# A change to a kernel

A Trainium2 kernel in Tile. Each change is traced through the code before it is run; then its result is given, and at the end why.

## The inputs

From the reference program:

~~~python
D_MODEL = 1024
BATCH = 1
SEQ = 256
DEPTH = 1
GDN_HEADS = 8
GDN_DK = 128
GDN_DV = 128
GDN_CONV = 4
CHUNK = 64
SC_WIDTH = D_MODEL
SC_CONV = 3
D_FF_RAW = (8 * D_MODEL + 2) // 3
D_FF = (D_FF_RAW + 255) // 256 * 256
EPS = 1e-6
N_MOD = 6
QK_W = GDN_HEADS * GDN_DK
V_W = GDN_HEADS * GDN_DV
QKV_W = 2 * QK_W + V_W
Q_OFF = 0
K_OFF = Q_OFF + QK_W
V_OFF = K_OFF + QK_W
Z_OFF = V_OFF + V_W
A_OFF = Z_OFF + V_W
BETA_OFF = A_OFF + GDN_HEADS
SCB_OFF = BETA_OFF + GDN_HEADS
SCC_OFF = SCB_OFF + SC_WIDTH
SCX_OFF = SCC_OFF + SC_WIDTH
GA_OFF = SCX_OFF + SC_WIDTH
GB_OFF = GA_OFF + D_MODEL
IN_COLS = GB_OFF + D_MODEL
DEPTH_2 = 2
N_MIXERS = 2
N_GLA = (DEPTH_2 + 1) // 2
N_MLA = DEPTH_2 // 2
GLA_HEADS = 4
GLA_DK = D_MODEL // 2 // GLA_HEADS
GLA_DV = D_MODEL // GLA_HEADS
GLA_GATE_RANK = 16
GLA_TAU = 16.0
GLA_CHUNK = 64
MLA_HEADS = 8
MLA_NOPE = 128
MLA_ROPE = 64
MLA_VDIM = 128
MLA_Q_RANK = 384
MLA_KV_RANK = 256
ROPE_THETA = 10000.0
Q_BLOCK = 128
def setup_inputs(seed=0):
    out = dict(first_inputs(seed))
    for name, value in second_inputs(seed + 1).items():
        if name != "x":
            out[name + "_2"] = value
    return out
def setup_inputs(seed=0):
    import zlib
    import numpy as np
    out = dict(_drawn_inputs(seed))
    spreads = {}
    factors = {'norm1_w': 5.473,
     'gdn_norm_w': 8.0,
     'norm2_w': 8.0,
     'norm_mix_2': 2.739,
     'norm_ffn_2': 3.241,
     'gla_g_out_2': 5.718,
     'mla_g_q_2': 8.0,
     'mla_g_kv_2': 8.0,
     'final_norm_2': 2.864}
    for name, (base, spread) in spreads.items():
        noise = np.random.default_rng([zlib.crc32(name.encode()), seed]).standard_normal(out[name].shape)
        drawn = base * np.exp(spread * noise) if base else spread * noise
        out[name] = jnp.asarray(drawn.astype(out[name].dtype))
    for name, factor in factors.items():
        out[name] = (out[name] * factor).astype(out[name].dtype)
    return out
~~~

## The kernel

This version passes the check below. Parts that the changes do not touch are left out, as marked.

~~~python
from contextlib import ExitStack
import numpy as np
import concourse.bass as bass
import concourse.tile as tile
from concourse import mybir
F32 = mybir.dt.float32
F32R = mybir.dt.float32r
I32 = mybir.dt.int32
AF = mybir.ActivationFunctionType
ALU = mybir.AluOpType
AX = mybir.AxisListType
LOW = 0
P = 128
T = 256
D = 1024
KC = 8
FF = 2816
EPS = 1e-6
NEG = -1.0e30
_CONST = {}
_PARAM = {}
def _const_blocks():
    i = np.arange(P)
    c64 = i % 64
    same = (i[:, None] // 64) == (i[None, :] // 64)
    s = np.arange(64)
    blocks = {}
    blocks["ident"] = np.eye(P)
    blocks["tri"] = (same & (i[:, None] <= i[None, :])).astype(np.float64)
    blocks["blk"] = same.astype(np.float64)
    blocks["strict"] = np.where(c64[:, None] > s[None, :], 0.0, NEG)
    blocks["incl_t"] = np.where(c64[:, None] <= s[None, :], 0.0, NEG)
    for m in (1, 2, 4, 8, 16, 32):
        blocks[f"M{m}"] = (
            ((c64[:, None] // (2 * m)) == (s[None, :] // (2 * m)))
            & ((c64[:, None] % (2 * m)) >= m)
            & ((s[None, :] % (2 * m)) < m)
        ).astype(np.float64)
    for m in (32, 16, 8, 4, 2, 1):
# ... lines 40 to 43 left out
        ).astype(np.float64)
    blocks["G0"] = (c64[:, None] == s[None, :]).astype(np.float64)
    caus = np.where(i[:, None] >= i[None, :], 0.0, NEG)
    blocks["caus"] = np.concatenate([caus, np.zeros((P, P)), caus], axis=1)
    sel = np.zeros((P, 4))
    for j in range(4):
        sel[32 * j, j] = 1.0
    blocks["sel"] = sel
    blocks["reset"] = np.broadcast_to((np.arange(T) % 64 != 0).astype(np.float64), (P, T))
    inv = 10000.0 ** (-np.arange(0, 64, 2, dtype=np.float64) / 64.0)
    blocks["invf"] = np.tile(inv, 4)[:, None]
    blocks["sgn"] = np.tile(np.repeat([-1.0, 1.0], 32), 2)[:, None]
    return blocks
def _pack(blocks, table):
    off = 0
    arrs = []
    for k, a in blocks.items():
        a = np.asarray(a)
        table[k] = (off, a.shape[1])
        off += a.shape[1]
        arrs.append(a.astype(np.float32, copy=False))
    return np.ascontiguousarray(np.concatenate(arrs, axis=1))
def _cols(v):
    return np.asarray(v).reshape(-1, P).T
def _wt(w, cols=256):
    k, f = w.shape
    return np.ascontiguousarray(
        w.reshape(k // P, P, f // cols, cols).transpose(2, 1, 0, 3)
    ).reshape(f // cols, P, (k // P) * cols)
def _wb(w, blocks=2):
    k, f = w.shape
    n = f // (blocks * P)
    return np.ascontiguousarray(
        w.reshape(k // P, P, n, blocks, P).transpose(2, 1, 3, 0, 4)
    ).reshape(n, P, blocks * k)
def _lay(a):
    o = {}
    o["xT"] = np.ascontiguousarray(a["x"][0].T.reshape(KC, P, T).transpose(1, 0, 2)).reshape(P, KC * T)
    ada = np.concatenate([a["w_ada"][0], a["w_ada_f"], a["ada_w_2"][0], a["ada_w_2"][1]], axis=1)
    o["wada"] = np.ascontiguousarray(
        ada.reshape(4, 2, P, 40, 512).transpose(3, 0, 2, 1, 4)
    ).reshape(160, P, 1024)
    w = a["w_in"][0]
    o["win"] = _wb(np.concatenate([
        w[:, 1024:1536], w[:, 0:512], w[:, 2048:2560],
        w[:, 1536:2048], w[:, 512:1024], w[:, 2560:3072],
# ... lines 90 to 95 left out
    fi = [a["w_ffn_in"][0], a["ffn_w_in_2"][0], a["ffn_w_in_2"][1]]
# ... lines 97 to 147 left out
def _kernel(tc, A, dbg=None):
    nc = tc.nc
    ctx = ExitStack()
    with ctx:
        _body(ctx, tc, nc, A, dbg or {})
def _body(ctx, tc, nc, A, dbg):
    pool = lambda name, bufs, **k: ctx.enter_context(tc.tile_pool(name=name, bufs=bufs, **k))
    const = pool("const", 1)
# ... lines 156 to 161 left out
    sml = pool("sml", 1)
    ps_mm = pool("psmm", 3, space=bass.MemoryType.PSUM)
    ps_ax = pool("psax", 4, space=bass.MemoryType.PSUM)
    ps_ad = pool("psad", 1, space=bass.MemoryType.PSUM)
    con = const.tile([P, sum(v[1] for v in _CONST.values())], F32, name="con")
    par = const.tile([P, sum(v[1] for v in _PARAM.values())], F32, name="par")
    def C(name, a=0, b=None):
        o, w = _CONST[name]
        return con[:, o + a:o + (w if b is None else b)]
    def R(name, a=0, b=None):
        o, w = _PARAM[name]
        return par[:, o + a:o + (w if b is None else b)]
    uid = [0]
    def nm(s):
        uid[0] += 1
        return f"{s}_{uid[0]}"
    def U(name, dt=F32):
        return unit.tile([P, 1024], dt, tag="unit", name=nm(name))
    def aux(name="aux"):
        return ps_ax.tile([P, 512], F32, tag="aux", name=nm(name))
    def mmb(name="mm"):
        return ps_mm.tile([P, 512], F32, tag="mm", name=nm(name))
    def t512(name):
        return tmp.tile([P, 512], F32, tag="t512", name=nm(name))
    def t256(name):
        return tmp.tile([P, T], F32, tag="t256", name=nm(name), bufs=4)
    def v3(ap, n):
        return ap.rearrange("p (a b) -> p a b", a=n)
    def flat(t):
        return t.rearrange("p a b -> p (a b)")
    vec, act, pe, gp = nc.vector, nc.scalar, nc.tensor, nc.gpsimd
    def bc(ap, n):
        return ap.unsqueeze(2).to_broadcast([ap.shape[0], ap.shape[1], n])
    def bm(ap, n):
        return ap.unsqueeze(1).to_broadcast([ap.shape[0], n, ap.shape[1]])
    def dump(name, ap):
        if name in dbg:
            nc.sync.dma_start(out=dbg[name], in_=ap)
    class Pair:
        def __init__(self, name, n):
            self.hi = [U(name + "h", F32R) for _ in range((n + 3) // 4)]
            self.lo = [U(name + "l", F32R) for _ in range((n + 3) // 4)]
        def __getitem__(self, i):
            return (self.hi, self.lo)[i]
        @staticmethod
        def at(u, c, n=1):
            return u[c // 4][:, (c % 4) * 256:(c % 4 + n) * 256]
        def split(self, c, n, src):
            h, l = self.at(self.hi, c, n), self.at(self.lo, c, n)
            act.copy(out=h, in_=src)
            vec.tensor_tensor(out=l, in0=src, in1=h.bitcast(F32), op=ALU.subtract)
    at = Pair.at
    nc.sync.dma_start(out=par, in_=A["par"])
    ones = const.tile([P, P], F32, name="ones")
    vec.memset(ones, 1.0)
    eps = const.tile([P, 1], F32, name="eps")
    vec.memset(eps, EPS)
    epsq = const.tile([P, 1], F32, name="epsq")
    vec.memset(epsq, 128.0 * EPS * EPS)
    wq = const.tile([P, P], F32, name="wq")
    vec.memset(wq, 128.0 * 128.0 * EPS)
    cact = const.tile([P, 16], F32, name="cact")
    act.activation(out=cact, in_=R("c"), func=AF.Silu)
    crep = const.tile([P, 16, 32], F32, name="crep")
    vec.tensor_copy(out=crep, in_=bc(cact, 32))
    mods = const.tile([P, 160], F32, name="mods")
    scl = const.tile([P, 56], F32, name="scl")
    x = const.tile([P, KC, T], F32, name="x")
    ident = C("ident")
    def load(src):
        cols = src.shape[1]
        raw = wraw.tile([P, 2048], F32, tag="raw", name=nm("raw"))
        nc.sync.dma_start(out=raw[:, :cols], in_=src)
        return raw
    def parts(raw, a, b):
        n = b - a
        hi = whi_p.tile([P, 1024], F32R, tag="whi", name=nm("whi"))
        act.copy(out=hi[:, :n], in_=raw[:, a:b])
        lo = wlo_p.tile([P, 1024], F32R, tag="wlo", name=nm("wlo"))
        vec.tensor_tensor(out=lo[:, :n], in0=raw[:, a:b], in1=hi[:, :n].bitcast(F32), op=ALU.subtract)
        return hi, lo
    WX = ((0, 0), (1, 0), (0, 1))
    XW = ((0, 0), (0, 1), (1, 0))
    def mm3(out, a, b, ks, fa, fb, first=True, last=True, order=WX):
        n = 3 * len(ks)
        i = 0
        for pa, pb in order:
            for k in ks:
                pe.matmul(out=out, lhsT=fa(a[pa], k), rhs=fb(b[pb], k),
                          start=(first and i == 0), stop=(last and i == n - 1))
                i += 1
    ada = {"cg": 4, "piece": 0, "mode": None, "ps": None, "acc": None, "due": 0.0}
    SC = {0: [(0, 8, "n1", 0)], 2: [(8, 32, "n2", 0)], 3: [(16, 56, "nf", 0)],
          4: [(24, 72, "nmix", 0)], 6: [(32, 96, "nffn", 0)],
          7: [(40, 120, "nmix", 8)], 9: [(48, 144, "nffn", 8)]}
    def ada_finish(g, ps):
        row = sml.tile([P, 512], F32, tag="adarow", name=nm("adarow"))
        act.copy(out=row, in_=ps)
        cp = aux("adac")
        for b in range(4):
            pe.matmul(out=cp[:, 4 * b:4 * b + 4], lhsT=row[:, b * P:(b + 1) * P], rhs=C("sel"),
                      start=True, stop=True)
        vec.tensor_tensor(
            out=v3(mods[:, g * 16:(g + 1) * 16], 4),
            in0=cp[:, 0:16].rearrange("p (b j) -> p j b", b=4),
            in1=v3(R("bada", g * 16, g * 16 + 16), 4), op=ALU.add)
        for so, mo, w, wo in SC.get(g, ()):
            vec.scalar_tensor_tensor(out=scl[:, so:so + 8], in0=mods[:, mo:mo + 8], scalar=1.0,
                                     in1=R(w, wo, wo + 8), op0=ALU.add, op1=ALU.mult)
    def ada_piece(mode):
        s = ada
        cg, pc = s["cg"], s["piece"]
        if cg >= 40:
            return
        j = cg % 4
        if pc == 0:
            s["mode"] = mode
            if j == 0:
                s["ps"] = ps_ad.tile([P, 512], F32, tag="ada", name=nm("adap"))
            if mode == "dve":
                s["acc"] = sml.tile([P, 512], F32, tag="adaacc", name=nm("adaacc"))
        ps, acc = s["ps"], s["acc"]
        rows = ps[32 * j:32 * j + 32, :]
        w = U("ada")
        nc.sync.dma_start(out=w, in_=A["wada"][4 * cg + pc])
        cb = 0 if cg < 16 else 8
        for kk in range(2):
            k = 2 * pc + kk
            wk = w[:, kk * 512:(kk + 1) * 512]
            if s["mode"] == "pe":
                pe.matmul(out=rows, lhsT=crep[:, cb + k, :], rhs=wk, start=(k == 0), stop=(k == KC - 1))
            else:
                sc = cact[:, cb + k:cb + k + 1]
                if k == 0:
                    vec.tensor_scalar(out=acc, in0=wk, scalar1=sc, scalar2=None, op0=ALU.mult)
                else:
                    vec.scalar_tensor_tensor(out=acc, in0=wk, scalar=sc, in1=acc, op0=ALU.mult, op1=ALU.add)
        if pc == 3:
            if s["mode"] == "dve":
                pe.matmul(out=rows, lhsT=ones[:, 0:32], rhs=acc, start=True, stop=True)
            if j == 3:
                ada_finish(cg // 4, ps)
            s["cg"], s["piece"] = cg + 1, 0
        else:
            s["piece"] = pc + 1
    def ada_low(mode):
        p = tc.cur_priority
        tc.cur_priority = p + LOW
        ada_piece(mode)
        tc.cur_priority = p
    def ada_run(mode, rate, until=40):
        if ada["cg"] >= until:
            return
        ada["due"] += rate
        while ada["due"] >= 1.0 and ada["cg"] < until:
            ada["due"] -= 1.0
            ada_low(mode)
    def ada_all(until, mode="pe"):
        while ada["cg"] < until:
            ada_piece(mode)
    bgs = {"mode": "pe", "rate": 0.0, "until": 40}
    def bg(w=1.0):
        ada_run(bgs["mode"], bgs["rate"] * w, bgs["until"])
    def bg_set(mode, rate, until):
        bgs.update(mode=mode, rate=rate, until=until)
    def rsqrt_cols(ps, scale, bias):
        n = ps.shape[1]
        v, y, a = (sml.tile([P, 8], F32, tag=f"rq{i}", name=nm("rq"), bufs=2)[:, 0:n] for i in range(3))
        vec.tensor_scalar(out=v, in0=ps, scalar1=scale, scalar2=bias, op0=ALU.mult, op1=ALU.add)
        vec.tensor_scalar(out=y.bitcast(I32), in0=v.bitcast(I32), scalar1=-0.5, scalar2=1597463007.0, op0=ALU.mult, op1=ALU.add)
        for _ in range(3):
            vec.tensor_tensor(out=a, in0=v, in1=y, op=ALU.mult)
            vec.scalar_tensor_tensor(out=a, in0=a, scalar=-0.5, in1=y, op0=ALU.mult, op1=ALU.mult)
            vec.scalar_tensor_tensor(out=y, in0=a, scalar=1.5, in1=y, op0=ALU.add, op1=ALU.mult)
        return y, v
    def rows(y):
        n = y.shape[1]
        d = t512("diag")
        vec.tensor_tensor(out=v3(d[:, 0:n * P], n), in0=bc(y, P), in1=bm(ident, n), op=ALU.mult)
        ps = aux("rows")
        pe.matmul(out=ps[:, 0:n * P], lhsT=ones, rhs=d[:, 0:n * P], start=True, stop=True)
        return ps[:, 0:n * P]
    class Ssq:
        def __init__(self):
            self.n = 0
            self.parts = []
        def add(self, blk):
            self.n += 1
            if self.n == 1:
                self.acc = sml.tile([P, T], F32, tag="ssacc", name=nm("ssacc"), bufs=2)
                act.activation(out=self.acc, in_=blk, func=AF.Square)
                self.parts = [self.acc]
                return
            sq = t256("sq")
            act.activation(out=sq, in_=blk, func=AF.Square)
            if self.n < KC:
                vec.tensor_tensor(out=self.acc, in0=self.acc, in1=sq, op=ALU.add)
            else:
                self.parts.append(sq)
        def rstd(self):
            ps = aux("ssq")
            for b in range(2):
                for i, s in enumerate(self.parts):
                    pe.matmul(out=ps[:, b:b + 1], lhsT=s[:, b * P:(b + 1) * P], rhs=ones[:, 0:1],
                              start=(i == 0), stop=(i == len(self.parts) - 1))
            return rows(rsqrt_cols(ps[:, 0:2], 1.0 / D, EPS)[0])
    def modulated(rstd, so, sh):
        X = Pair("x", KC)
        ts = []
        tt = [U("hn"), U("hn")]
        for c in range(KC):
            t = at(tt, c)
            vec.scalar_tensor_tensor(out=t, in0=x[:, c], scalar=scl[:, so + c:so + c + 1], in1=rstd,
                                     op0=ALU.mult, op1=ALU.mult)
            act.activation(out=at(X.hi, c), in_=t, func=AF.Identity, bias=mods[:, sh + c:sh + c + 1], scale=1.0)
            ts.append(t)
        for c in range(KC):
            vec.scalar_tensor_tensor(out=at(X.lo, c), in0=ts[c], scalar=mods[:, sh + c:sh + c + 1],
                                     in1=at(X.hi, c).bitcast(F32), op0=ALU.add, op1=ALU.subtract)
        return X
    def full(X):
        hf = [U("hf"), U("hf")]
        for u in range(2):
            vec.tensor_tensor(out=hf[u], in0=X.hi[u].bitcast(F32), in1=X.lo[u].bitcast(F32), op=ALU.add)
        return hf
    blk = lambda w, k: w[:, k * P:(k + 1) * P]
    def tile_fm(src, X):
        raw = load(src)
        ps = mmb()
        for j in range(2):
            W = parts(raw, j * 1024, (j + 1) * 1024)
            mm3(ps[:, j * 256:(j + 1) * 256], W, X, range(KC), blk, at)
        return ps
    def gemm(src, n, X, evac, t0=0):
        for t in range(n):
            evac(t, tile_fm(src[t0 + t], X))
            bg()
            yield
    def gemm_tok(src, n, X, evac, t0=0):
        for t in range(n):
            raw = load(src[t0 + t])
            ps = [mmb(), mmb()]
            for kh in range(2):
                W = parts(raw, kh * 1024, (kh + 1) * 1024)
# ... lines 406 to 411 left out
            yield
    def drain(g):
        for _ in g:
            pass
    def weave(*gens):
        live = [[g, r, 0.0] for g, r in gens]
        while live:
            for e in list(live):
                e[2] += e[1]
                while e[2] >= 1.0:
                    e[2] -= 1.0
                    if next(e[0], "end") == "end":
                        live.remove(e)
                        break
    def chain(*gs):
        for g in gs:
            yield from g
    def resid_block(g, ssq, c, ps):
        vec.scalar_tensor_tensor(out=x[:, c], in0=ps, scalar=g[:, c:c + 1], in1=x[:, c], op0=ALU.mult, op1=ALU.add)
        ssq.add(x[:, c])
    def residual(g, ssq):
        def evac(t, ps):
            for j in range(2):
                resid_block(g, ssq, 2 * t + j, ps[:, j * 256:(j + 1) * 256])
        return evac
    def ffn(n, so, sh, ssq_in, g):
        X = modulated(ssq_in.rstd(), so, sh)
        H = Pair("f", 22)
        cur = [None]
        def evac(t, ps):
            s = t256("fs")
            act.activation(out=s, in_=ps[:, 0:256], func=AF.Silu)
            if t % 2 == 0:
                cur[0] = t512("fg")
            vec.tensor_tensor(out=cur[0][:, (t % 2) * 256:(t % 2) * 256 + 256], in0=s, in1=ps[:, 256:512], op=ALU.mult)
            if t % 2 == 1:
                H.split(t - 1, 2, cur[0])
        drain(gemm(A[f"fi{n}"], 22, X, evac))
        ssq = Ssq()
        for pr in range(4):
            for j in range(2):
                c = 2 * pr + j
                ps = mmb()
                raw = load(A[f"fo{n}"][c])
                for q in range(2):
                    mm3(ps[:, 0:256], parts(raw, q * 1024, (q + 1) * 1024), H, range(8), blk,
                        lambda h, k: at(h, 8 * q + k), first=(q == 0), last=False)
                if j == 0:
                    rest = load(A[f"fp{n}"][pr])
                mm3(ps[:, 0:256], parts(rest, j * 768, (j + 1) * 768), H, range(6), blk,
                    lambda h, k: at(h, 16 + k), first=False)
                bg(1.4)
                resid_block(g, ssq, c, ps[:, 0:256])
        return ssq
    def padded():
        pad = pad_p.tile([P, 2, 260], F32, tag="pad", name=nm("pad"))
        gp.memset(pad[:, :, 0:4], 0.0)
        return pad
    def taps(pad, width, wname, blk0):
        y = t512("cy")
        for j in range(2):
            yj = y[:, j * 256:(j + 1) * 256]
            w = [R(wname, (blk0 + j) * width + i, (blk0 + j) * width + i + 1) for i in range(width)]
            act.mul(yj, pad[:, j, 4:260], w[width - 1])
            for i in range(width - 1):
                o = 4 - (width - 1) + i
                vec.scalar_tensor_tensor(out=yj, in0=pad[:, j, o:o + 256], scalar=w[i], in1=yj,
                                         op0=ALU.mult, op1=ALU.add)
        return y
    def gdn_block(ssq):
        X = modulated(ssq.rstd(), 0, 0)
        kqv = {}
        def ev_qkv(t, ps):
            g, kind, pr = t // 6, (t % 6) // 2, t % 2
            if pr == 0:
                kqv[g, kind] = U("kqv")
            pad = padded()
            act.copy(out=pad[:, :, 4:260], in_=v3(ps, 2))
            y = taps(pad, 4, "gcw", 2 * t)
            act.activation(out=kqv[g, kind][:, pr * 512:(pr + 1) * 512], in_=y, func=AF.Silu)
        G0 = gemm(A["win"], 6, X, ev_qkv)
        next(G0)
        hf = full(X)
        wab = sml.tile([P, 128], F32, tag="wab", name="wab")
        nc.sync.dma_start(out=wab, in_=A["wab"])
        aps = aux("ab")
        for b in range(2):
            for k in range(KC):
                pe.matmul(out=aps[:, b * 16:(b + 1) * 16], lhsT=at(hf, k)[:, b * P:(b + 1) * P],
                          rhs=wab[:, k * 16:(k + 1) * 16], start=(k == 0), stop=(k == KC - 1))
        next(G0)
        s16 = lambda n: sml.tile([P, 16], F32, tag=n, name=nm(n))
        abv = aps[:, 0:32].rearrange("p (b q g i) -> p q g b i", b=2, q=2, g=2)
        z, beta, e, s_, s2, p_, g = (s16(f"g{i}") for i in range(7))
        ea = sml.tile([P, 8], F32, tag="ea", name="ea")
# ... lines 507 to 511 left out
        vec.tensor_scalar(out=beta, in0=beta, scalar1=1.0, scalar2=None, op0=ALU.add)
        vec.reciprocal(out=beta, in_=beta)
        act.activation(out=e, in_=z, func=AF.Abs)
        act.activation(out=e, in_=e, func=AF.Exp, scale=-1.0)
        vec.tensor_scalar(out=s_, in0=e, scalar1=2.0, scalar2=None, op0=ALU.add)
        vec.reciprocal(out=s_, in_=s_)
        vec.tensor_tensor(out=s_, in0=s_, in1=e, op=ALU.mult)
        vec.tensor_tensor(out=s2, in0=s_, in1=s_, op=ALU.mult)
        vec.tensor_scalar(out=p_, in0=s2, scalar1=1.0 / 17.0, scalar2=None, op0=ALU.mult)
        for d in (15, 13, 11, 9, 7, 5, 3):
            vec.scalar_tensor_tensor(out=p_, in0=p_, scalar=1.0 / d, in1=s2, op0=ALU.add, op1=ALU.mult)
        vec.scalar_tensor_tensor(out=p_, in0=p_, scalar=1.0, in1=s_, op0=ALU.add, op1=ALU.mult)
        vec.tensor_scalar(out=z, in0=z, scalar1=0.0, scalar2=None, op0=ALU.max)
        vec.scalar_tensor_tensor(out=z, in0=p_, scalar=2.0, in1=z, op0=ALU.mult, op1=ALU.add)
# ... lines 526 to 532 left out
        gcl = sml.tile([P, 32], F32, tag="gcl", name="gcl")
# ... lines 534 to 536 left out
        vec.tensor_tensor(out=skd, in0=gcl[:, 16:32], in1=gc, op=ALU.subtract)
        act.activation(out=skd, in_=skd, func=AF.Exp)
        act.activation(out=skb, in_=gc, func=AF.Exp)
        vec.tensor_tensor(out=skb, in0=skb, in1=beta, op=ALU.mult)
        next(G0)
        def decays(gg):
# ... lines 543 to 559 left out
            egl = sml.tile([P, 16], F32, tag=f"egl{gg}", name=f"egl{gg}")
# ... lines 561 to 567 left out
        def delta(gg):
# ... lines 569 to 581 left out
            tn = lambda i: sml.tile([P, 8], F32, tag=f"kn{gg}_{i}", name=nm("kn"))
# ... lines 583 to 608 left out
            LQ = U("LQ")
            L, QK = v3(LQ[:, 0:512], 8), v3(LQ[:, 512:1024], 8)
# ... lines 611 to 624 left out
            T_, TT = TTt[:, 0:512], TTt[:, 512:1024]
            Lm, BT = LBt[:, 0:512], LBt[:, 512:1024]
            vec.tensor_tensor(out=v3(Lm, 8), in0=L, in1=bm(C("M1"), 8), op=ALU.mult)
            vec.tensor_tensor(out=v3(T_, 8), in0=bm(C("G0"), 8), in1=v3(Lm, 8), op=ALU.subtract)
# ... lines 629 to 649 left out
            TT = v3(TT, 8)
# ... lines 651 to 659 left out
            SV = U("SV")
# ... lines 661 to 700 left out
        def ev_z(t, ps):
            if t % 2 == 0:
                zs.append(U("zs"))
            act.activation(out=zs[-1][:, (t % 2) * 512:(t % 2) * 512 + 512], in_=ps, func=AF.Silu)
# ... lines 705 to 710 left out
                act.copy(out=gcs, in_=tile_fm(A["win"][12 + t], X))
# ... lines 712 to 714 left out
                vec.tensor_tensor(out=pad[:, :, 4:260], in0=v3(tile_fm(A["win"][16 + t], X), 2), in1=v3(gcs, 2), op=ALU.mult)
# ... lines 716 to 718 left out
                vec.tensor_tensor(out=y, in0=y, in1=tile_fm(A["win"][20 + t], X), op=ALU.mult)
# ... lines 720 to 722 left out
        def yb():
            for t in range(4):
                th = t512("th")
                act.activation(out=th, in_=tile_fm(A["win"][24 + t], X), func=AF.Tanh, scale=0.5)
                bg()
                yield
                if t % 2 == 0:
                    mb.append(U("mb"))
                vec.scalar_tensor_tensor(out=mb[-1][:, (t % 2) * 512:(t % 2) * 512 + 512], in0=th, scalar=1.0,
                                         in1=tile_fm(A["wsc"][t], SCp[0]), op0=ALU.add, op1=ALU.mult)
                bg()
                yield
# ... lines 735 to 737 left out
        O = Pair("o", KC)
# ... lines 739 to 757 left out
        M = Pair("m", KC)
        for t in range(4):
            th = t512("th")
            act.activation(out=th, in_=tile_fm(A["win"][32 + t], X), func=AF.Tanh, scale=0.5)
# ... lines 762 to 764 left out
            M.split(2 * t, 2, th)
            bg()
        g1 = sml.tile([P, 8], F32, tag="g1h", name="g1h")
        vec.tensor_scalar(out=g1, in0=mods[:, 16:24], scalar1=0.5, scalar2=None, op0=ALU.mult)
        ssq = Ssq()
        drain(gemm(A["wo"], 4, M, residual(g1, ssq)))
        return ssq
    def gla_block(ssq, so, sh, gate):
        X = modulated(ssq.rstd(), so, sh)
        q_, k_ = U("gq"), U("gk")
        def ev_qk(t, ps):
            if t < 2:
                act.mul(q_[:, t * 512:(t + 1) * 512], ps, 128.0 ** -0.5)
            else:
                act.copy(out=k_[:, (t - 2) * 512:(t - 1) * 512], in_=ps)
        Gq = gemm(A["gin"], 4, X, ev_qk)
        next(Gq)
        hf = full(X)
        wl = sml.tile([P, 128], F32, tag="wab", name="wglr")
        nc.sync.dma_start(out=wl, in_=A["glr"])
        wg = tmp.tile([16, 512], F32, tag="t512", name="wgate")
        nc.sync.dma_start(out=wg, in_=A["ggate"])
        ps = aux("glr")
        for k in range(KC):
            pe.matmul(out=ps[0:16, 0:256], lhsT=wl[:, k * 16:(k + 1) * 16], rhs=at(hf, k), start=(k == 0), stop=(k == KC - 1))
        gl = tmp.tile([16, 256], F32, tag="t256", name="glrs", bufs=4)
# ... lines 791 to 804 left out
        vec.scalar_tensor_tensor(out=la, in0=z, scalar=0.0, in1=la, op0=ALU.min, op1=ALU.subtract)
# ... lines 806 to 808 left out
        ITAU = 1.0 / 16.0
# ... lines 810 to 813 left out
        def ev_v(t, ps):
            for bb in range(2):
                act.copy(out=vt[bb][:, t * 256:(t + 1) * 256], in_=ps[bb][:, 0:256])
        def ev_r(t, ps):
            act.activation(out=ro[t // 2][:, (t % 2) * 512:(t % 2) * 512 + 512], in_=ps, func=AF.Silu)
        AT = t512("gAT")
# ... lines 820 to 847 left out
                    vec.tensor_tensor(out=v3(AT, 8), in0=v3(ps, 8), in1=bm(C("G0"), 8), op=ALU.mult)
# ... lines 849 to 887 left out
        vec.tensor_tensor(out=q_, in0=q_, in1=eb, op=ALU.mult)
# ... lines 889 to 904 left out
        O = Pair("go", KC)
# ... lines 906 to 923 left out
            vec.tensor_tensor(out=v3(oh, 2), in0=v3(oh, 2), in1=bm(grs[h], 2), op=ALU.mult)
            O.split(2 * h, 2, oh)
        ssq = Ssq()
        drain(gemm(A["gout"], 4, O, residual(gate, ssq)))
        return ssq
    def rope_tables(cosR, sinS):
        pi_ = tmp.tile([P, T], I32, tag="t256", name="posi", bufs=4)
        nc.sync.dma_start(out=pi_, in_=A["pos"].to_broadcast([P, T]))
        ang = t256("ang")
        vec.tensor_copy(out=ang, in_=pi_)
        vec.tensor_scalar(out=ang, in0=ang, scalar1=C("invf"), scalar2=None, op0=ALU.mult)
        two_pi = 2.0 * np.pi
        parts = []
        rem = two_pi
        for bits in (11, 11, 11, 24):
            sc = 2.0 ** (bits - 1 - np.floor(np.log2(rem)))
            v = np.floor(rem * sc) / sc
            parts.append(float(v))
            rem -= v
        for magic in (1.5 * 2.0 ** 35, 1.5 * 2.0 ** 23):
            kf = t256("kf")
            vec.tensor_scalar(out=kf, in0=ang, scalar1=1.0 / two_pi, scalar2=None, op0=ALU.mult)
            vec.tensor_scalar(out=kf, in0=kf, scalar1=magic, scalar2=None, op0=ALU.add)
            vec.tensor_scalar(out=kf, in0=kf, scalar1=magic, scalar2=None, op0=ALU.subtract)
            for c in parts:
                vec.scalar_tensor_tensor(out=ang, in0=kf, scalar=-c, in1=ang, op0=ALU.mult, op1=ALU.add)
        fold, red = t256("fold"), t256("red")
        vec.tensor_scalar(out=fold, in0=ang, scalar1=-1.0, scalar2=float(np.pi), op0=ALU.mult, op1=ALU.add)
        vec.tensor_tensor(out=red, in0=ang, in1=fold, op=ALU.min)
        vec.tensor_scalar(out=fold, in0=red, scalar1=-1.0, scalar2=-float(np.pi), op0=ALU.mult, op1=ALU.add)
        vec.tensor_tensor(out=red, in0=red, in1=fold, op=ALU.max)
        act.activation(out=sinS, in_=red, func=AF.Sin)
        vec.tensor_scalar(out=sinS, in0=sinS, scalar1=C("sgn"), scalar2=None, op0=ALU.mult)
        act.activation(out=ang, in_=ang, func=AF.Abs)
        vec.tensor_scalar(out=ang, in0=ang, scalar1=-1.0, scalar2=float(np.pi / 2), op0=ALU.mult, op1=ALU.add)
        act.activation(out=cosR, in_=ang, func=AF.Sin)
    def mla_block(ssq, so, sh, gate, cs):
        cosR, sinS = cs[:, 0:256], cs[:, 256:512]
        X = modulated(ssq.rstd(), so, sh)
        pr = [U("mproj"), U("mproj")]
        def ev_p(t, ps):
            act.copy(out=at(pr, 2 * t, 2), in_=ps)
        drain(gemm(A["min"], 3, X, ev_p))
        CQ, CK = Pair("cq", 3), Pair("ck", 2)
        sp = aux("msq")
        for q, (c0, n) in enumerate(((3, 2), (0, 3))):
            sqs = []
            for c in range(n):
# ... lines 972 to 974 left out
            for b in range(2):
                for c in range(n):
                    pe.matmul(out=sp[:, 2 * q + b:2 * q + b + 1], lhsT=sqs[c][:, b * P:(b + 1) * P], rhs=ones[:, 0:1],
                              start=(c == 0), stop=(c == n - 1))
        rr = rows(rsqrt_cols(sp[:, 0:4], 1.0, EPS)[0])
        for q, (c0, n, w, dst) in enumerate(((3, 2, "mgkv", CK), (0, 3, "mgq", CQ))):
            for c in range(n):
                t = t256("mt")
                vec.scalar_tensor_tensor(out=t, in0=at(pr, c0 + c), scalar=R(w, c, c + 1), in1=rr[:, q * 256:(q + 1) * 256],
                                         op0=ALU.mult, op1=ALU.mult)
                dst.split(c, 1, t)
        def rope(dst, src, sw, n):
            for a in range(4):
                c = a ^ 1
                nc.sync.dma_start(out=sw[32 * a:32 * a + 32], in_=src[32 * c:32 * c + 32])
            vec.tensor_tensor(out=v3(dst, n), in0=v3(src, n), in1=bm(cosR, n), op=ALU.mult)
            vec.tensor_tensor(out=v3(sw, n), in0=v3(sw, n), in1=bm(sinS, n), op=ALU.mult)
            vec.tensor_tensor(out=dst, in0=dst, in1=sw, op=ALU.add)
# ... lines 993 to 996 left out
        def up_q(i):
            raw = load(A["qup"][i])
            for hf in range(2):
                W = parts(raw, hf * 768, (hf + 1) * 768)
                ps = mmb()
                for j in range(2):
                    mm3(ps[:, j * 256:(j + 1) * 256], W, CQ, range(3), lambda w, k: blk(w, 3 * j + k), at)
                act.copy(out=(qn[i] if i < 2 else qr)[:, hf * 512:hf * 512 + 512], in_=ps)
        up_q(2)
        rope(qr, qr, qsw, 4)
        raw = load(A["kup"][0])
        for hf in range(4):
            if hf % 2 == 0:
                W = parts(raw, hf * 512, hf * 512 + 1024)
# ... lines 1011 to 1016 left out
        raw = load(A["vup"][0])
        Wk = [parts(raw, 0, 1024), parts(raw, 1024, 2048)]
        W = [[Wk[k][i] for k in range(2)] for i in range(2)]
# ... lines 1020 to 1027 left out
        O = Pair("mo", KC)
        scale = 192.0 ** -0.5
        s_t = {}
        def score(h):
# ... lines 1032 to 1041 left out
            m3 = sml.tile([P, 8], F32, tag="m3", name=nm("m3"), bufs=4)
# ... lines 1043 to 1050 left out
        def attend(h):
            s = s_t.pop(h)
            tp = aux("pT")
            for i in range(3):
                pe.transpose(tp[:, i * P:(i + 1) * P], s[:, i * P:(i + 1) * P], ident)
            pT = t512("pT")
            act.copy(out=pT[:, 0:384], in_=tp[:, 0:384])
            op = aux("mo")
            v0, v1 = vt[0][:, h * P:(h + 1) * P], vt[1][:, h * P:(h + 1) * P]
            pe.matmul(out=op[:, 0:P], lhsT=v0, rhs=pT[:, 0:P], start=True, stop=True)
            pe.matmul(out=op[:, P:2 * P], lhsT=v0, rhs=pT[:, P:2 * P], start=True, stop=False)
            pe.matmul(out=op[:, P:2 * P], lhsT=v1, rhs=pT[:, 2 * P:3 * P], start=False, stop=True)
            O.split(h, 1, op[:, 0:256])
# ... lines 1064 to 1066 left out
            if h >= 2:
                attend(h - 2)
        ssq = Ssq()
        drain(gemm(A["mout"], 4, O, residual(gate, ssq)))
        return ssq
    ada["cg"] = 0
    for i in range(16):
        ada_piece("pe")
        if i == 3:
            nc.sync.dma_start(out=x, in_=v3(A["xT"], KC))
        if i == 7:
            nc.sync.dma_start(out=con, in_=A["con"])
    ssq = Ssq()
    for c in range(KC):
        ssq.add(x[:, c])
    bg_set("pe", 0.8, 12)
    ssq = gdn_block(ssq)
    ada_all(12)
    bg_set("dve", 1.4, 24)
    ssq = ffn(0, 8, 24, ssq, mods[:, 40:48])
    ada_all(20)
    rstd = ssq.rstd()
    sqs = []
    for c in range(KC):
        t = t256("xf")
        if c % 4 == 0:
            sqf = U("sqf")
        sq = at([sqf], c % 4)
        vec.scalar_tensor_tensor(out=t, in0=x[:, c], scalar=scl[:, 16 + c:17 + c], in1=rstd, op0=ALU.mult, op1=ALU.mult)
        act.activation(out=sq, in_=t, func=AF.Square, bias=mods[:, 48 + c:49 + c], scale=1.0)
        vec.tensor_scalar(out=x[:, c], in0=t, scalar1=mods[:, 48 + c:49 + c], scalar2=None, op0=ALU.add)
        sqs.append(sq)
    ssq = Ssq()
    ssq.parts = sqs
    bg_set("pe", 0.8, 28)
    ssq = gla_block(ssq, 24, 64, mods[:, 80:88])
    ada_all(28)
    bg_set("dve", 1.4, 40)
    cs = sml.tile([P, 512], F32, tag="cs", name="cs")
    ssq = ffn(1, 32, 88, ssq, mods[:, 104:112])
    rope_tables(cs[:, 0:256], cs[:, 256:512])
    ada_all(40)
    ssq = mla_block(ssq, 40, 112, mods[:, 128:136], cs)
    ssq = ffn(2, 48, 136, ssq, mods[:, 152:160])
    rstd = ssq.rstd()
    for c in range(KC):
        vec.scalar_tensor_tensor(out=x[:, c], in0=x[:, c], scalar=R("nfin", c, c + 1), in1=rstd, op0=ALU.mult, op1=ALU.mult)
        if c % 2:
            nc.sync.dma_start(out=A["out"][:, (c - 1) * 256:(c + 1) * 256], in_=flat(x[:, c - 1:c + 1]))
def kernel(**inputs):
    import concourse.bacc as bacc
# ... lines 1118 to 1121 left out
    for k, v in lay.items():
        arrays[f"in_{k}_dram"] = v
        aps[k] = nc.dram_tensor(f"in_{k}_dram", v.shape, mybir.dt.from_np(v.dtype), kind="ExternalInput").ap()
    aps["out"] = nc.dram_tensor("out_0_dram", (P, KC * T), F32, kind="ExternalOutput").ap()
# ... lines 1126 to 1131 left out
~~~

## The check

Each version is built for the chip and then run in the instruction-level simulator with its race detector on. The run must end, and the outputs must be finite and agree with the reference within bounds. A version can fail by a data race, a semaphore race, a deadlock, NaN or inf, wrong values, a read of memory that it has not written, or a refusal by the build. The simulator fills memory that was never written with NaN and refuses most reads of bytes that still belong to an earlier tile. Tile gives a tile its slot at its first write; tiles of one tag take their slots in the order in which the code first writes them, while other ready work may be reordered; a deadlock over slots is found when the kernel is built.

## Change 1, to the kernel above

~~~diff
--- before.py
+++ after.py
@@ -9,8 +9,8 @@
 AF = mybir.ActivationFunctionType
 ALU = mybir.AluOpType
 AX = mybir.AxisListType
-LOW = 0
 P = 128
+RG, R0, R1, RM = 0.5, 0.4, 0.4, 0.5
 T = 256
 D = 1024
 KC = 8
@@ -25,7 +25,11 @@
     same = (i[:, None] // 64) == (i[None, :] // 64)
     s = np.arange(64)
     blocks = {}
+    sel = np.zeros((P, 4))
+    for j in range(4):
+        sel[32 * j, j] = 1.0
     blocks["ident"] = np.eye(P)
+    blocks["sel"] = sel
     blocks["tri"] = (same & (i[:, None] <= i[None, :])).astype(np.float64)
     blocks["blk"] = same.astype(np.float64)
     blocks["strict"] = np.where(c64[:, None] > s[None, :], 0.0, NEG)
@@ -45,10 +49,6 @@
     blocks["G0"] = (c64[:, None] == s[None, :]).astype(np.float64)
     caus = np.where(i[:, None] >= i[None, :], 0.0, NEG)
     blocks["caus"] = np.concatenate([caus, np.zeros((P, P)), caus], axis=1)
-    sel = np.zeros((P, 4))
-    for j in range(4):
-        sel[32 * j, j] = 1.0
-    blocks["sel"] = sel
     blocks["reset"] = np.broadcast_to((np.arange(T) % 64 != 0).astype(np.float64), (P, T))
     inv = 10000.0 ** (-np.arange(0, 64, 2, dtype=np.float64) / 64.0)
     blocks["invf"] = np.tile(inv, 4)[:, None]
@@ -81,7 +81,7 @@
     o["xT"] = np.ascontiguousarray(a["x"][0].T.reshape(KC, P, T).transpose(1, 0, 2)).reshape(P, KC * T)
     ada = np.concatenate([a["w_ada"][0], a["w_ada_f"], a["ada_w_2"][0], a["ada_w_2"][1]], axis=1)
     o["wada"] = np.ascontiguousarray(
-        ada.reshape(4, 2, P, 40, 512).transpose(3, 0, 2, 1, 4)
+        ada.reshape(KC, P, 20, 1024).transpose(2, 0, 1, 3).reshape(10, 2, KC, P, 1024).transpose(0, 2, 1, 3, 4)
     ).reshape(160, P, 1024)
     w = a["w_in"][0]
     o["win"] = _wb(np.concatenate([
@@ -214,6 +214,8 @@
     nc.sync.dma_start(out=par, in_=A["par"])
     ones = const.tile([P, P], F32, name="ones")
     vec.memset(ones, 1.0)
+    zero = const.tile([P, 512], F32R, name="zero")
+    vec.memset(zero.bitcast(F32), 0.0)
     eps = const.tile([P, 1], F32, name="eps")
     vec.memset(eps, EPS)
     epsq = const.tile([P, 1], F32, name="epsq")
@@ -250,10 +252,19 @@
                 pe.matmul(out=out, lhsT=fa(a[pa], k), rhs=fb(b[pb], k),
                           start=(first and i == 0), stop=(last and i == n - 1))
                 i += 1
-    ada = {"cg": 4, "piece": 0, "mode": None, "ps": None, "acc": None, "due": 0.0}
+    ada = {"load": 0, "use": 0, "q": [], "due": 0.0, "ps": None, "acc": None, "pe": False}
     SC = {0: [(0, 8, "n1", 0)], 2: [(8, 32, "n2", 0)], 3: [(16, 56, "nf", 0)],
           4: [(24, 72, "nmix", 0)], 6: [(32, 96, "nffn", 0)],
           7: [(40, 120, "nmix", 8)], 9: [(48, 144, "nffn", 8)]}
+    def ada_load():
+        s = ada["load"]
+        if s >= 80:
+            return
+        ada["load"] = s + 1
+        w = [U("ada"), U("ada")]
+        for h in range(2):
+            nc.sync.dma_start(out=w[h], in_=A["wada"][2 * s + h])
+        ada["q"].append(w)
     def ada_finish(g, ps):
         row = sml.tile([P, 512], F32, tag="adarow", name=nm("adarow"))
         act.copy(out=row, in_=ps)
@@ -268,62 +279,70 @@
         for so, mo, w, wo in SC.get(g, ()):
             vec.scalar_tensor_tensor(out=scl[:, so:so + 8], in0=mods[:, mo:mo + 8], scalar=1.0,
                                      in1=R(w, wo, wo + 8), op0=ALU.add, op1=ALU.mult)
-    def ada_piece(mode):
-        s = ada
-        cg, pc = s["cg"], s["piece"]
-        if cg >= 40:
+    def ada_use(mode):
+        if not ada["q"]:
+            if ada["load"] >= 80:
+                return
+            ada_load()
+        s = ada["use"]
+        ada["use"] = s + 1
+        w = ada["q"].pop(0)
+        g, k = s // KC, s % KC
+        if k == 0:
+            ada["ps"], ada["acc"], ada["pe"] = None, None, False
+        if ada["ps"] is None and (mode == "pe" or k == KC - 1):
+            ada["ps"] = ps_ad.tile([P, 512], F32, tag="ada", name=nm("adap"))
+        ps = ada["ps"]
+        kc = k if g < 4 else KC + k
+        if mode == "pe":
+            last = k == KC - 1 and ada["acc"] is None
+            for j in range(4):
+                pe.matmul(out=ps[32 * j:32 * j + 32, :], lhsT=crep[:, kc, :],
+                          rhs=w[j // 2][:, (j % 2) * 512:(j % 2) * 512 + 512], start=not ada["pe"], stop=last)
+            ada["pe"] = True
+        else:
+            sc = cact[:, kc:kc + 1]
+            if ada["acc"] is None:
+                ada["acc"] = [U("adaacc"), U("adaacc")]
+                for h in range(2):
+                    vec.tensor_scalar(out=ada["acc"][h], in0=w[h], scalar1=sc, scalar2=None, op0=ALU.mult)
+            else:
+                for h in range(2):
+                    vec.scalar_tensor_tensor(out=ada["acc"][h], in0=w[h], scalar=sc, in1=ada["acc"][h],
+                                             op0=ALU.mult, op1=ALU.add)
+        if k == KC - 1:
+            if ada["acc"] is not None:
+                for j in range(4):
+                    pe.matmul(out=ps[32 * j:32 * j + 32, :], lhsT=ones[:, 0:32],
+                              rhs=ada["acc"][j // 2][:, (j % 2) * 512:(j % 2) * 512 + 512],
+                              start=not ada["pe"], stop=True)
+            ada_finish(g, ps)
+    def ada_fill(n, until=80):
+        while len(ada["q"]) < n and ada["load"] < until:
+            ada_load()
+    def ada_flush(extra=0):
+        n = len(ada["q"])
+        for i in range(extra):
+            ada_load()
+        while ada["q"]:
+            ada_use("pe")
+    def ada_all(groups, mode="pe"):
+        while ada["use"] < KC * groups:
+            ada_use(mode)
+    bgs = {"mode": "pe", "rate": 0.0, "until": 80}
+    def bg(w=1.0):
+        if ada["load"] >= bgs["until"] and not ada["q"]:
             return
-        j = cg % 4
-        if pc == 0:
-            s["mode"] = mode
-            if j == 0:
-                s["ps"] = ps_ad.tile([P, 512], F32, tag="ada", name=nm("adap"))
-            if mode == "dve":
-                s["acc"] = sml.tile([P, 512], F32, tag="adaacc", name=nm("adaacc"))
-        ps, acc = s["ps"], s["acc"]
-        rows = ps[32 * j:32 * j + 32, :]
-        w = U("ada")
-        nc.sync.dma_start(out=w, in_=A["wada"][4 * cg + pc])
-        cb = 0 if cg < 16 else 8
-        for kk in range(2):
-            k = 2 * pc + kk
-            wk = w[:, kk * 512:(kk + 1) * 512]
-            if s["mode"] == "pe":
-                pe.matmul(out=rows, lhsT=crep[:, cb + k, :], rhs=wk, start=(k == 0), stop=(k == KC - 1))
-            else:
-                sc = cact[:, cb + k:cb + k + 1]
-                if k == 0:
-                    vec.tensor_scalar(out=acc, in0=wk, scalar1=sc, scalar2=None, op0=ALU.mult)
-                else:
-                    vec.scalar_tensor_tensor(out=acc, in0=wk, scalar=sc, in1=acc, op0=ALU.mult, op1=ALU.add)
-        if pc == 3:
-            if s["mode"] == "dve":
-                pe.matmul(out=rows, lhsT=ones[:, 0:32], rhs=acc, start=True, stop=True)
-            if j == 3:
-                ada_finish(cg // 4, ps)
-            s["cg"], s["piece"] = cg + 1, 0
-        else:
-            s["piece"] = pc + 1
-    def ada_low(mode):
-        p = tc.cur_priority
-        tc.cur_priority = p + LOW
-        ada_piece(mode)
-        tc.cur_priority = p
-    def ada_run(mode, rate, until=40):
-        if ada["cg"] >= until:
-            return
-        ada["due"] += rate
-        while ada["due"] >= 1.0 and ada["cg"] < until:
+        ada["due"] += bgs["rate"] * w
+        while ada["due"] >= 1.0:
             ada["due"] -= 1.0
-            ada_low(mode)
-    def ada_all(until, mode="pe"):
-        while ada["cg"] < until:
-            ada_piece(mode)
-    bgs = {"mode": "pe", "rate": 0.0, "until": 40}
-    def bg(w=1.0):
-        ada_run(bgs["mode"], bgs["rate"] * w, bgs["until"])
-    def bg_set(mode, rate, until):
+            if ada["q"] and ada["use"] < bgs["until"]:
+                ada_use(bgs["mode"])
+            if ada["load"] < bgs["until"]:
+                ada_load()
+    def bg_set(mode, rate, until, depth=1):
         bgs.update(mode=mode, rate=rate, until=until)
+        ada_fill(depth, until)
     def rsqrt_cols(ps, scale, bias):
         n = ps.shape[1]
         v, y, a = (sml.tile([P, 8], F32, tag=f"rq{i}", name=nm("rq"), bufs=2)[:, 0:n] for i in range(3))
@@ -360,10 +379,11 @@
                 self.parts.append(sq)
         def rstd(self):
             ps = aux("ssq")
-            for b in range(2):
-                for i, s in enumerate(self.parts):
+            pe.matmul(out=ps[:, 0:2], lhsT=zero[:, 0:P].bitcast(F32), rhs=ones[:, 0:2], start=True, stop=False)
+            for i, s in enumerate(self.parts):
+                for b in range(2):
                     pe.matmul(out=ps[:, b:b + 1], lhsT=s[:, b * P:(b + 1) * P], rhs=ones[:, 0:1],
-                              start=(i == 0), stop=(i == len(self.parts) - 1))
+                              start=False, stop=(i == len(self.parts) - 1 and b == 1))
             return rows(rsqrt_cols(ps[:, 0:2], 1.0 / D, EPS)[0])
     def modulated(rstd, so, sh):
         X = Pair("x", KC)
@@ -392,8 +412,33 @@
             W = parts(raw, j * 1024, (j + 1) * 1024)
             mm3(ps[:, j * 256:(j + 1) * 256], W, X, range(KC), blk, at)
         return ps
-    def gemm(src, n, X, evac, t0=0):
-        for t in range(n):
+    def lead_load(src, n=2):
+        raws = [load(src[t]) for t in range(n)]
+        return [[parts(raw, j * 1024, (j + 1) * 1024) for j in range(2)] for raw in raws]
+    def lead(tiles, X, evac):
+        pss = []
+        for W in tiles:
+            ps = mmb()
+            pss.append(ps)
+            pe.matmul(out=ps, lhsT=zero[:, 0:P], rhs=zero, start=True, stop=False)
+            for k in range(KC):
+                for j in range(2):
+                    for p in range(2):
+                        pe.matmul(out=ps[:, j * 256:(j + 1) * 256], lhsT=blk(W[j][p], k), rhs=at(X.hi, k),
+                                  start=False, stop=False)
+        for t, (W, ps) in enumerate(zip(tiles, pss)):
+            for j in range(2):
+                for k in range(KC):
+                    pe.matmul(out=ps[:, j * 256:(j + 1) * 256], lhsT=blk(W[j][0], k), rhs=at(X.lo, k),
+                              start=False, stop=(j == 1 and k == KC - 1))
+            evac(t, ps)
+    def gemm(src, n, X, evac, t0=0, pre=None):
+        i0 = 0
+        if pre is not None:
+            lead(pre, X, evac)
+            i0 = len(pre)
+            yield
+        for t in range(i0, n):
             evac(t, tile_fm(src[t0 + t], X))
             bg()
             yield
@@ -434,8 +479,11 @@
             for j in range(2):
                 resid_block(g, ssq, 2 * t + j, ps[:, j * 256:(j + 1) * 256])
         return evac
-    def ffn(n, so, sh, ssq_in, g):
+    def ffn(n, so, sh, ssq_in, g, bgp, fill):
+        pre = lead_load(A[f"fi{n}"])
         X = modulated(ssq_in.rstd(), so, sh)
+        ada_flush()
+        bg_set(*bgp)
         H = Pair("f", 22)
         cur = [None]
         def evac(t, ps):
@@ -446,7 +494,7 @@
             vec.tensor_tensor(out=cur[0][:, (t % 2) * 256:(t % 2) * 256 + 256], in0=s, in1=ps[:, 256:512], op=ALU.mult)
             if t % 2 == 1:
                 H.split(t - 1, 2, cur[0])
-        drain(gemm(A[f"fi{n}"], 22, X, evac))
+        drain(gemm(A[f"fi{n}"], 22, X, evac, pre=pre))
         ssq = Ssq()
         for pr in range(4):
             for j in range(2):
@@ -461,6 +509,8 @@
                 mm3(ps[:, 0:256], parts(rest, j * 768, (j + 1) * 768), H, range(6), blk,
                     lambda h, k: at(h, 16 + k), first=False)
                 bg(1.4)
+                if c == 4:
+                    ada_fill(*fill)
                 resid_block(g, ssq, c, ps[:, 0:256])
         return ssq
     def padded():
@@ -479,7 +529,9 @@
                                          op0=ALU.mult, op1=ALU.add)
         return y
     def gdn_block(ssq):
+        pre = lead_load(A["win"])
         X = modulated(ssq.rstd(), 0, 0)
+        bg_set("pe", RG, 8 * 3, 1)
         kqv = {}
         def ev_qkv(t, ps):
             g, kind, pr = t // 6, (t % 6) // 2, t % 2
@@ -489,8 +541,9 @@
             act.copy(out=pad[:, :, 4:260], in_=v3(ps, 2))
             y = taps(pad, 4, "gcw", 2 * t)
             act.activation(out=kqv[g, kind][:, pr * 512:(pr + 1) * 512], in_=y, func=AF.Silu)
-        G0 = gemm(A["win"], 6, X, ev_qkv)
+        G0 = gemm(A["win"], 6, X, ev_qkv, pre=pre)
         next(G0)
+        nc.sync.dma_start(out=con[:, P + 4:], in_=A["con"][:, P + 4:])
         hf = full(X)
         wab = sml.tile([P, 128], F32, tag="wab", name="wab")
         nc.sync.dma_start(out=wab, in_=A["wab"])
@@ -767,17 +820,23 @@
         g1 = sml.tile([P, 8], F32, tag="g1h", name="g1h")
         vec.tensor_scalar(out=g1, in0=mods[:, 16:24], scalar1=0.5, scalar2=None, op0=ALU.mult)
         ssq = Ssq()
-        drain(gemm(A["wo"], 4, M, residual(g1, ssq)))
+        ada_all(3)
+        G = gemm(A["wo"], 4, M, residual(g1, ssq))
+        next(G)
+        ada_fill(6)
+        drain(G)
         return ssq
     def gla_block(ssq, so, sh, gate):
+        pre = lead_load(A["gin"])
         X = modulated(ssq.rstd(), so, sh)
+        ada_flush(2)
         q_, k_ = U("gq"), U("gk")
         def ev_qk(t, ps):
             if t < 2:
                 act.mul(q_[:, t * 512:(t + 1) * 512], ps, 128.0 ** -0.5)
             else:
                 act.copy(out=k_[:, (t - 2) * 512:(t - 1) * 512], in_=ps)
-        Gq = gemm(A["gin"], 4, X, ev_qk)
+        Gq = gemm(A["gin"], 4, X, ev_qk, pre=pre)
         next(Gq)
         hf = full(X)
         wl = sml.tile([P, 128], F32, tag="wab", name="wglr")
@@ -924,7 +983,10 @@
             vec.tensor_tensor(out=v3(oh, 2), in0=v3(oh, 2), in1=bm(grs[h], 2), op=ALU.mult)
             O.split(2 * h, 2, oh)
         ssq = Ssq()
-        drain(gemm(A["gout"], 4, O, residual(gate, ssq)))
+        G = gemm(A["gout"], 4, O, residual(gate, ssq))
+        next(G)
+        ada_fill(6)
+        drain(G)
         return ssq
     def rope_tables(cosR, sinS):
         pi_ = tmp.tile([P, T], I32, tag="t256", name="posi", bufs=4)
@@ -959,11 +1021,14 @@
         act.activation(out=cosR, in_=ang, func=AF.Sin)
     def mla_block(ssq, so, sh, gate, cs):
         cosR, sinS = cs[:, 0:256], cs[:, 256:512]
+        pre = lead_load(A["min"])
         X = modulated(ssq.rstd(), so, sh)
+        ada_flush()
+        bg_set("pe", RM, 80, 6)
         pr = [U("mproj"), U("mproj")]
         def ev_p(t, ps):
             act.copy(out=at(pr, 2 * t, 2), in_=ps)
-        drain(gemm(A["min"], 3, X, ev_p))
+        drain(gemm(A["min"], 3, X, ev_p, pre=pre))
         CQ, CK = Pair("cq", 3), Pair("ck", 2)
         sp = aux("msq")
         for q, (c0, n) in enumerate(((3, 2), (0, 3))):
@@ -977,6 +1042,7 @@
                     pe.matmul(out=sp[:, 2 * q + b:2 * q + b + 1], lhsT=sqs[c][:, b * P:(b + 1) * P], rhs=ones[:, 0:1],
                               start=(c == 0), stop=(c == n - 1))
         rr = rows(rsqrt_cols(sp[:, 0:4], 1.0, EPS)[0])
+        ada_flush()
         for q, (c0, n, w, dst) in enumerate(((3, 2, "mgkv", CK), (0, 3, "mgq", CQ))):
             for c in range(n):
                 t = t256("mt")
@@ -1067,24 +1133,26 @@
             if h >= 2:
                 attend(h - 2)
         ssq = Ssq()
-        drain(gemm(A["mout"], 4, O, residual(gate, ssq)))
+        ada_all(9)
+        G = gemm(A["mout"], 4, O, residual(gate, ssq))
+        next(G)
+        ada_fill(8)
+        drain(G)
         return ssq
-    ada["cg"] = 0
-    for i in range(16):
-        ada_piece("pe")
-        if i == 3:
+    for i in range(KC):
+        ada_load()
+        if i == 0:
+            nc.sync.dma_start(out=con[:, 0:P + 4], in_=A["con"][:, 0:P + 4])
+        if i == 2:
             nc.sync.dma_start(out=x, in_=v3(A["xT"], KC))
-        if i == 7:
-            nc.sync.dma_start(out=con, in_=A["con"])
     ssq = Ssq()
     for c in range(KC):
         ssq.add(x[:, c])
-    bg_set("pe", 0.8, 12)
+    ada_flush()
     ssq = gdn_block(ssq)
-    ada_all(12)
-    bg_set("dve", 1.4, 24)
-    ssq = ffn(0, 8, 24, ssq, mods[:, 40:48])
-    ada_all(20)
+    ssq = ffn(0, 8, 24, ssq, mods[:, 40:48], ("dve", R0, 40, 2), (6, 48))
+    ada_all(5)
+    pre = None
     rstd = ssq.rstd()
     sqs = []
     for c in range(KC):
@@ -1098,16 +1166,12 @@
         sqs.append(sq)
     ssq = Ssq()
     ssq.parts = sqs
-    bg_set("pe", 0.8, 28)
     ssq = gla_block(ssq, 24, 64, mods[:, 80:88])
-    ada_all(28)
-    bg_set("dve", 1.4, 40)
     cs = sml.tile([P, 512], F32, tag="cs", name="cs")
-    ssq = ffn(1, 32, 88, ssq, mods[:, 104:112])
+    ssq = ffn(1, 32, 88, ssq, mods[:, 104:112], ("dve", R1, 64, 2), (6, 72))
     rope_tables(cs[:, 0:256], cs[:, 256:512])
-    ada_all(40)
     ssq = mla_block(ssq, 40, 112, mods[:, 128:136], cs)
-    ssq = ffn(2, 48, 136, ssq, mods[:, 152:160])
+    ssq = ffn(2, 48, 136, ssq, mods[:, 152:160], ("pe", 0.0, 80, 0), (0,))
     rstd = ssq.rstd()
     for c in range(KC):
         vec.scalar_tensor_tensor(out=x[:, c], in0=x[:, c], scalar=R("nfin", c, c + 1), in1=rstd, op0=ALU.mult, op1=ALU.mult)
~~~

### Trace

1. The hunks in the order of the diff.
- Constants: `LOW` goes; `RG, R0, R1, RM` come.
- `_const_blocks`: `sel` moves to columns 128..131 of `con`.
- `_lay`: `wada` is reordered.
- `zero`, `[P, 512]` F32R, is new in `const`.
- Ada machinery: 80 steps `s = 8*g + k`. Each loads two `unit` tiles into `ada["q"]`; `ada_use` feeds `ps_ad` or two `adaacc` units; `ada_finish(g)` writes `mods` and `scl`.
- `Ssq.rstd`: a zero matmul opens the bank.
- `lead_load`, `lead`, `pre`: the first two weight tiles are split early.
- `ffn`, `gdn_block`, `gla_block`, `mla_block` gain fills and flushes around `modulated`.
- `con` is loaded in two DMAs.
- The top level drops `ada_all(12)`, `ada_all(20)`, `ada_all(28)`, `ada_all(40)` and keeps only `ada_all(5)` there.

2. Is the weight order right? `reshape(KC, P, 20, 1024)`, then `(2,0,1,3)`, then a split of 20 into 10×2, then `(0,2,1,3,4)`, gives index `16*g + 2*k + h`. `ada_load` reads `2*s + h` with `s = 8g + k`, which is the same. Row group `j` takes half `j // 2`, columns `(j % 2)*512`, so global columns are `2048*g + 512*j`, as old `cg = 4g + j` had. `g < 4` picks the first conditioning vector, matching `cg < 16`. `ada_finish` therefore gets the same layout.

3. Do the PSUM flags in `ada_use` hold? For the first PE step `start=not ada["pe"]` is True for all four `j`; the flag turns True only after the loop. Outputs start at partitions 0, 32, 64, 96, and the Trainium skill's PSUM page states that a first matmul clears its bank only in the quadrants it writes. The four groups do not clear each other. With a mix of modes, the `ones` matmul at `k == 7` has `start=not ada["pe"]`, so it adds after PE steps and overwrites when there were none. This closes.

4. Do `rstd` and `lead` lose partial sums? Both open with one zero matmul with `start=True` over the whole used width (`ps[:, 0:2]`, `ps` of 512), and everything after has `start=False`. The bits are set on all columns, so every later matmul adds. The two interleaved columns of `rstd` are safe by that opening matmul. `lead` covers hi·hi, lo·hi and hi·lo, the three products of `WX`. `zero` is written by `memset(zero.bitcast(F32), 0.0)` before use; whether the builder wants another producer for an F32R operand is not settled by any page.

5. Is `con` read before its bytes arrive? The first DMA covers columns 0..131, `ident` and `sel`. Until `next(G0)` returns, the reads are `rows` (`ident`) and `ada_finish` (`sel`); `taps` reads `par`. With `pre`, the first `next(G0)` runs tiles 0 and 1 and yields. The rest is loaded directly after it, ahead of the `tri` and mask users. This closes by `con[:, P + 4:]`.

6. Slots. The `unit`, `raw`, `whi` and `wlo` counts stand in lines 156 to 161, left out, so no total can be formed. Live units in `ffn(0)`: X 4, H 12, queue 4, `adaacc` 2, so 22; at `c == 4`, H 12 plus a queue of 12, so 24. The verdict cannot rest on them.

7. Which ada groups are finished at each `modulated`? Run the counters.
- Start: 8 loads, `ada_flush()`, use = 8: group 0. `modulated(.., 0, 0)` reads `scl[0:8]`, written at g 0. Ready.
- `gdn_block`: until 24; `ada_all(3)` brings use = 24. `ada_fill(6)` brings load = 30.
- `ffn(0)`: `modulated(.., 8, 24)` needs `scl[8:16]`, g 2. Ready. Flush: use = 30. `bg_set("dve", 0.4, 40, 2)`: loads 30, 31. The 20 `bg()` calls give about 8 steps, and `bg(1.4)` gives the last ones, use = 40. At `c == 4`, `ada_fill(6, 48)` brings load = 46. `ada_all(5)` finds or makes use = 40.
- The xf loop reads `scl[16:24]` and `mods[48:56]`, both g 3. Ready.

8. `gla_block`: `modulated(.., 24, 64)` needs `scl[24:32]`, g 4, written at use = 40. Ready. `ada_flush(2)` loads 46 and 47 and uses the queue: use = 48, so groups 0 to 5 are finished. The gate `mods[80:88]` is g 5. Ready. `bgs` still holds until 40, so `bg` returns at `ada["load"] >= bgs["until"] and not ada["q"]`. At the end `ada_fill(6)` only loads: load = 54, use = 48.

9. `ffn(1, 32, 88, ...)`: is `scl[32:40]` there? Its only writer is `6: [(32, 96, "nffn", 0)]`, inside `ada_finish(6)`, which runs at step `s = 55`. `ffn` runs `pre = lead_load(...)`, then `X = modulated(ssq_in.rstd(), so, sh)`, then `ada_flush()`. At `modulated` use is 48: group 6 has not begun. The flush afterwards reaches only 54; steps 54 and 55 come from `bg` inside the GEMM. The read `scalar=scl[:, so + c:so + c + 1]` with `so = 32` precedes its writer in code order. Tile tracks a read against earlier accesses, so the later write is ordered behind the read.

10. Could another line write those columns? `scl` is a `const` tile of 56 columns with no memset; writers are the SC entries, each of eight columns, and only g 6 names 32. The old code had `ada_all(28)` before this call, which finished groups 0 to 6; the diff removes it. The partly left-out bodies of `gla_block` hold no printed call that would advance the count; the unchanged lines could only reach it through `bg`, which step 8 shows returning.

11. Remaining places. `mla_block` needs `scl[40:48]`, g 7, use = 64: the dve steps of `ffn(1)` run to 64, so it is ready. `ffn(2)` needs `scl[48:56]`, g 9, step 79; `ada_all(9)` leaves use = 72, `ada_fill(8)` only loads, and `modulated` again precedes `ada_flush()`. The same fault occurs a second time.

12. Consequence. The bytes of `scl[:, 32:40]` belong to no earlier tile: `const` is allocated once, and nothing wrote them. They hold the simulator's NaN fill. The `scalar_tensor_tensor` in `modulated` multiplies by that scalar, so `t`, `X.hi` and `X.lo` become NaN in all eight blocks, then the FFN, then `x`. This is certain on every schedule, because it follows from code order. A build refusal over slots or the F32R `zero` remains possible but unshown. The forecast is NaN on the way, with its origin in an unwritten scale column; the unwritten-read label is the nearest alternative.

Verdict before the run: it produces NaN or inf (chance of passing: 4 in 100).

### Result

The version read memory that it had not written, or went out of bounds.

~~~text
RuntimeError: Attempt to read data for sbuf tensor scl_106 (id: 16) accessed memory that's uninitialized
~~~

## Trying a fix

Step 9 found it. The unwritten `scl_106` fits `scl[:, 32:40]`, whose group 6 is unfinished at `modulated`. The repair finishes group 6 before `ffn(1)` and guarantees group 9 before `ffn(2)`; the mid-block `ada_flush()` in `mla_block` makes use at least 76 there, not 72.

~~~diff
--- before.py
+++ after.py
@@ -1168,8 +1168,10 @@
     ssq.parts = sqs
     ssq = gla_block(ssq, 24, 64, mods[:, 80:88])
+    ada_all(7)
     cs = sml.tile([P, 512], F32, tag="cs", name="cs")
     ssq = ffn(1, 32, 88, ssq, mods[:, 104:112], ("dve", R1, 64, 2), (6, 72))
     rope_tables(cs[:, 0:256], cs[:, 256:512])
     ssq = mla_block(ssq, 40, 112, mods[:, 128:136], cs)
+    ada_all(10)
     ssq = ffn(2, 48, 136, ssq, mods[:, 152:160], ("pe", 0.0, 80, 0), (0,))
     rstd = ssq.rstd()
~~~

`ada_all(7)` consumes the six queued steps and loads two more, so use is 56 and `scl[:, 32:40]` is written. The dve steps of `ffn(1)` still reach 64 for group 7. `ada_all(10)` ends at 80, or does nothing if already there. Queued `unit` tiles are consumed before X is created, so slot demand should not rise. The remaining risk is wrong values from the interleaved PSUM groups, which the first fault could have hidden; that is judged small. Chance of passing: 85 in 100.

The patched version passed the check.

The run confirms that finishing group 6 first removes the unwritten read; on a chip the patched version was not run. It is a cure: `ada_all(7)` puts the writer of `scl[:, 32:40]` before its reader. In the code it moves steps 48 to 55 ahead of `ffn(1)`. `ada_all(10)` was not tested alone, so its need is not proven.

## Why change 1 failed

Tile orders a read behind the writes that precede it in the code; it cannot make a read wait for a write that is created later. That rule follows from the order of the code, and the runs bear it out. Before the change, `ada_all(28)` ahead of `ffn(1, 32, 88, ...)` finished groups 0 to 6. A chip would be harmed too: by code order it would scale by whatever those bytes held (not run).

The trace in hindsight. The cause was found in step 9.

Step 11 is false in "`ada_all(9)` leaves use = 72". The first `ada_flush()` in `mla_block` gives 70, `bg_set("pe", RM, 80, 6)` loads to 76, and the second flush leaves at least 76, so `ada_all(9)` does nothing. Group 9 needs 80. Whether left-out lines of `mla_block` reach it is not printed, so "The same fault occurs a second time" was a guess. The first run stopped earlier, and in the patched version `ada_all(10)` rules the fault out, so neither run tested it.

Step 12 is false in "The forecast is NaN on the way": the simulator refused the unwritten read itself. The build doubts of steps 4, 6 and 12 are settled for the simulator: the kernel was built and ran up to the refused read, and the patched version passed.

To carry over. When a change moves background work that computes parameters and drops the calls that finish it, count the steps actually used, not those loaded, at each first read of a parameter. A flush placed after the read does not count.
